# A change to a kernel

A Trainium2 kernel in Tile for eight cores. Each change is traced through the code before it is run; then its result is given, and at the end why.

## The inputs

From the reference program:

~~~python
D_MODEL = 1024
BATCH = 1
SEQ = 1024
DEPTH = 1
HEAD_DIM = 64
ROPE_THETA = 10000.0
EPS = 1e-6
ATTN_SCALE = HEAD_DIM ** -0.5
Q_BLOCK = 128
DSA_HEADS = 8
DSA_Q_RANK = 256
DSA_KV_RANK = 128
IDX_HEADS = 8
IDX_DIM = 64
IDX_SCALE = IDX_HEADS ** -0.5 * IDX_DIM ** -0.5
DSA_TOPK_MAX = 256
NSA_HEADS = 8
NSA_KV_HEADS = 2
NSA_GROUP = NSA_HEADS // NSA_KV_HEADS
CMP_BLOCK = 32
CMP_STRIDE = 16
SLC_BLOCK = 64
SLC_COUNT = 16
WINDOW = 512
FORCE_BONUS = 1e4
MIX_WIDTH = DSA_HEADS * HEAD_DIM + NSA_HEADS * HEAD_DIM
IN_SIZES = (DSA_Q_RANK, DSA_KV_RANK, IDX_DIM, IDX_HEADS,
            NSA_HEADS * HEAD_DIM, 3 * 2 * NSA_KV_HEADS * HEAD_DIM, NSA_HEADS * 3)
IN_WIDTH = sum(IN_SIZES)
MEM_LEN = 256
XATTN_HEADS = 4
XATTN_HEAD_DIM = 128
D_FF = 4 * D_MODEL
kernel_name = "hybrid_dsa_nsa_memory_block"
~~~

The reference program's inputs, by name, type and shape, before any split over the cores:

~~~text
x: bfloat16 [1, 1024, 1024]
mem: bfloat16 [1, 256, 1024]
norm1_g: bfloat16 [1, 1024]
w_in: bfloat16 [1, 1024, 1760]
dsa_cq_g: bfloat16 [1, 256]
dsa_ckv_g: bfloat16 [1, 128]
w_dsa_uq: bfloat16 [1, 256, 512]
w_dsa_ukv: bfloat16 [1, 128, 128]
w_idx_q: bfloat16 [1, 256, 512]
idx_k_ln_g: bfloat16 [1, 64]
idx_k_ln_b: bfloat16 [1, 64]
dsa_qn_g: bfloat16 [1, 64]
dsa_kn_g: bfloat16 [1, 64]
nsa_cmp_pe: bfloat16 [1, 2, 32, 64]
w_nsa_cmp: bfloat16 [1, 2, 32, 64, 64]
nsa_qn_g: bfloat16 [1, 64]
nsa_kn_g: bfloat16 [1, 3, 64]
w_out: bfloat16 [1, 1024, 1024]
norm2_g: bfloat16 [1, 1024]
mem_norm_g: bfloat16 [1, 1024]
w_xq: bfloat16 [1, 1024, 512]
w_xk: bfloat16 [1, 1024, 512]
w_xv: bfloat16 [1, 1024, 512]
xq_norm_g: bfloat16 [1, 128]
xk_norm_g: bfloat16 [1, 128]
w_xo: bfloat16 [1, 512, 1024]
norm3_g: bfloat16 [1, 1024]
w_ff_in: bfloat16 [1, 1024, 4096]
w_ff_out: bfloat16 [1, 4096, 1024]
~~~

## The kernel

This version passes the check below. Parts that the changes do not touch are left out, as marked.

~~~python
import numpy as np
import concourse.bass as bass
import concourse.tile as tile
from concourse import mybir
F32 = mybir.dt.float32
F16 = mybir.dt.float16
BF16 = mybir.dt.bfloat16
ALU = mybir.AluOpType
ACT = mybir.ActivationFunctionType
AX = mybir.AxisListType
NEG = -1.0e30
EPS = 1e-6
NITER = 12
NWARM = 8
ALLC = [list(range(8))]
def input_shard_spec():
    return {
        "mem": (None, "hbm", None),
        "w_xk": (None, None, ("core_a", "core_b")),
        "w_xv": (None, None, ("core_a", "core_b")),
    }
def _bf16(a):
    import ml_dtypes
    return np.ascontiguousarray(a, dtype=np.float32).astype(ml_dtypes.bfloat16)
def _tables():
    inv = (10000.0 ** (-np.arange(32) / 32)).astype(np.float32)
    def cs(pos):
        ang = pos.astype(np.float32)[:, None] * inv[None]
        c, s = np.cos(ang), np.sin(ang)
        return np.concatenate([c, c, -s, s], -1).astype(np.float32)
# ... lines 31 to 41 left out
    for c in range(8):
# ... lines 43 to 49 left out
        fm[c] = np.where(tk[None] <= (8 * i + c)[:, None, None], 0, NEG)
    core = np.concatenate([dm, wm, cm.reshape(8, 128, 504), fm.reshape(8, 128, 1024)], -1)
    rep = np.zeros((128, 8, 8, 16), np.float32)
    rept = np.zeros((128, 8, 128), np.float32)
# ... lines 54 to 59 left out
    sharedf = np.concatenate([np.eye(128, dtype=np.float32), ropec, np.broadcast_to(255.0 - np.arange(9, dtype=np.float32), (128, 9))], -1)
    return rope, _bf16(core), _bf16(shared), sharedf
def kernel(tc, ins, outs):
    nc = tc.nc
# ... lines 64 to 70 left out
    V, S, G, T, Y = nc.vector, nc.scalar, nc.gpsimd, nc.tensor, nc.sync
# ... lines 72 to 75 left out
    with tc.sbuf_pool(name="pp", bufs=1) as pp, tc.psum_pool(name="ps", bufs=1) as ps:
        cnt = [0]
        def P(shape, dt, name, pool=pp, tag=None, bufs=1):
            cnt[0] += 1
            return pool.tile(shape, dt, name=f"{name}_{cnt[0]}", tag=tag or f"{name}_{cnt[0]}", bufs=bufs)
        def PS(n, dt=F32, tag="a", bufs=2):
            cnt[0] += 1
            return ps.tile([128, n], dt, name=f"ps{tag}_{cnt[0]}", tag=f"ps{tag}", bufs=bufs)
        def row_bc(dst, ap1d, n, eng):
            eng.dma_start(out=dst, in_=ap1d.rearrange("(o n) -> o n", o=1).broadcast_to([128, n]))
# ... lines 86 to 89 left out
        gB = P([128, 2, 1024], BF16, "gB")
        idb = P([128, 128], BF16, "idb")
        idf = sharedf[:, 0:128]
        ropec = sharedf[:, 128:256]
# ... lines 94 to 99 left out
        MKV = P([128, 8, 256], F16, "MKV")
        xg = P([128, 2, 128], BF16, "xg")
        epsc = P([128, 1], F32, "epsc")
        V.memset(epsc[:], EPS)
        def rstd_of(ss, n, dim, pool, name, parts=128, newton=False):
            r = P([128, n], F32, name + "r", pool)
            if not newton:
# ... lines 107 to 124 left out
        w_in = P([128, 8, 1760], BF16, "w_in", ap, tag="win")
        core = P([128, 1784], BF16, "core", pb)
        rope = P([128, 128], F32, "rope", pb)
        g1 = P([128, 1024], BF16, "g1", ap)
        Y.dma_start(out=x_sb[:], in_=x_d.rearrange("(i c) d -> i c d", c=8)[:, bass.ds(pid, 1), :].rearrange("i c d -> i (c d)"))
        row_bc(g1[:], w["norm1_g"], 1024, S)
        S.dma_start(out=idb[:], in_=shared_d[:, 2048:2176])
        def w_in_load(a, b):
            Y.dma_start(out=w_in[:, :, a:b], in_=w["w_in"][:, a:b].rearrange("(k p) n -> p k n", p=128))
# ... lines 134 to 145 left out
        def gld(slot, ap1d, n=64):
            row_bc(hg[:, slot:slot + n // 64, :].rearrange("p a b -> p (a b)"), ap1d, n, G)
# ... lines 148 to 169 left out
        wxkv = m8[:, 2048:4096].rearrange("p (k n) -> p k n", k=8)
        dm, wm = core[:, 0:128], core[:, 128:256]
        fmm = core[:, 760:1784]
        ms_cm = tc.manual_schedule(engines={mybir.EngineType.PE, mybir.EngineType.DVE, mybir.EngineType.Activation, mybir.EngineType.Pool})
        ms_cm.__enter__()
# ... lines 175 to 178 left out
        for _ in range(NWARM):
            T.matmul(warm[:], onesb[:], wsrc, start=True, stop=True)
        V.tensor_copy(id16[:], idb[:])
        vrow = P([128, 5, 65], F16, "vrow", ap)
        G.memset(vrow[:], 1.0)
# ... lines 184 to 197 left out
        def x_tr(i, row, hf):
            xtp[i, hf] = PS(512, BF16, "a")
            for k in range(4):
                kk = 4 * hf + k
                T.transpose(xtp[i, hf][:, k * 128:(k + 1) * 128], row[:, kk * 128:(kk + 1) * 128], idb[:])
            S.copy(xT[i][:, 4 * hf:4 * hf + 4, :].rearrange("p a b -> p (a b)"), xtp[i, hf][:])
        for hf in range(2):
# ... lines 205 to 214 left out
        def proj_mm(ci, hls=(0, 1), ks=range(8)):
            a, b = chunks[ci]
            for hl in hls:
                for k in ks:
                    T.matmul(pj[ci][:, 0:b - a], xT[hl][:, k, :], w_in[:, k, a:b], start=(k == 0 and hl == 0), stop=(k == 7 and hl == 1))
        def proj_evac(ci, act):
            a, b = chunks[ci]
            if act:
                S.activation(proj[:, a:b], pj[ci][:, 0:b - a], ACT.Copy, scale=rs1[:, 0:1])
            else:
                V.tensor_scalar(proj[:, a:b], pj[ci][:, 0:b - a], rs1[:, 0:1], None, op0=ALU.mult)
        kvn = proj[:, 968:1736].rearrange("p (b k g d) -> p b k g d", b=3, k=2, g=2)
        def rope_apply(dst, src, n, eng, table, parts=128):
            c2 = table[0:parts, 0:64].unsqueeze(1).broadcast_to([parts, n, 64])
            en = "g" if eng is G else "v"
            t1 = P([128, n, 64], F32, "rp1", ap, tag=f"rp1{en}_{n}")
            t2 = P([128, n, 64], F32, "rp2", ap, tag=f"rp2{en}_{n}")
            eng.tensor_tensor(t1[0:parts], src, c2, op=ALU.mult)
            for half in range(2):
                s = table[0:parts, 64 + 32 * half:96 + 32 * half].unsqueeze(1).broadcast_to([parts, n, 32])
                eng.tensor_tensor(t2[0:parts, :, 32 * half:32 * half + 32], src[:, :, 32 - 32 * half:64 - 32 * half], s, op=ALU.mult)
            eng.tensor_tensor(dst, t1[0:parts], t2[0:parts], op=ALU.add)
        khl = P([128, 9, 2, 64], F16, "khl", ap)
        ktl = P([128, 10, 128], F16, "ktl", ap)
        KI = P([128, 8, 128], F16, "KI", ap)
        KR = P([128, 8, 5, 128], F16, "KR", ap)
        VG = P([128, 8, 5, 65], F16, "VG", pb)
        CP = P([128, 8, 256], F32, "CP", tag="wxB")
        KB = P([128, 5, 8, 8, 16], F16, "KB", pb)
# ... lines 244 to 268 left out
        proj_mm(0, (1,))
        proj_evac(0, False)
        S.activation(j2[:], proj[:, 0:256], ACT.Square, accum_out=st[:, 0:1])
        S.activation(j3[:], proj[:, 256:384], ACT.Square, accum_out=st[:, 1:2])
# ... lines 273 to 321 left out
        def q_proj(j):
            qp = PS(512, F32, "p", 4)
            n_ = 0
            for t in (cch, ccl):
                for k in range(2):
                    T.matmul(qp[:], t[:, k, :], w_uq[:, k, j * 512:(j + 1) * 512], start=(n_ == 0), stop=(n_ == 3))
                    n_ += 1
            return qp[:].rearrange("p (h d) -> p h d", h=8)
        def q_hilo(j, src, eng, hicopy):
            rope_apply(qr_[j], src, 8, eng, rope)
            hicopy(qh_[j][0], qr_[j].unsqueeze(2).broadcast_to([128, 8, 2, 64]))
            eng.tensor_tensor(qh_[j][1], qr_[j], qh_[j][0][:, :, 0], op=ALU.subtract)
        def q_tr(j, evs, tag="p", nb=4):
            pair = []
            for hl in range(2):
                tp = PS(1024, F16, tag, nb)
                n_ = 64 if hl else 128
                for h in range(8):
                    T.transpose(tp[0:n_, h * 128:(h + 1) * 128], qh_[j][1][:, h] if hl else qh_[j][0][:, h].rearrange("p a b -> p (a b)"), id16[:])
                dst = P([128, 8, 8, 16], F16, f"qT{j}{hl}", pb, tag=f"qT{j}{hl}")
                evs[hl](dst[0:n_], tp[0:n_].rearrange("p (h b q) -> p b h q", h=8, b=8))
                pair.append(dst[:].rearrange("p b h q -> p b (h q)"))
            qT[j] = pair
        qi_ps = q_proj(0)
        kvp = PS(512, F32, "p", 4)
        T.matmul(kvp[:, 0:128], cch[:, 2, :], w_ukv[:], start=True, stop=False)
        T.matmul(kvp[:, 0:128], ccl[:, 2, :], w_ukv[:], start=False, stop=True)
        kir = P([128, 1, 64], F32, "kir", ap, tag="kir")
        rope_apply(kir[:], ki[:], 1, G, rope)
# ... lines 351 to 373 left out
        cg_.wait_inc(s0, i0, acquire=[KI[:]])
        for t in (m8[0:1, 0:1], m8[0:1, 1024:1025], m8[0:1, 2048:2049], xg[0:1, 0, 0:1], core[0:1, 0:1], gB[0:1, 0, 0:1]):
            G.memset(t, 0.0)
        Y.dma_start(out=mem, in_=mem_d)
# ... lines 378 to 381 left out
        row_bc(xg[:, 0, :], w["xq_norm_g"], 128, Y)
        Y.dma_start(out=core[:], in_=core_d[bass.ds(pid, 1), :, :].rearrange("o p f -> (o p) f"))
        row_bc(gB[:, 0, :], w["norm2_g"], 1024, Y)
        row_bc(gB[:, 1, :], w["norm3_g"], 1024, Y)
        pep = PS(1024, BF16, "a")
        peT = P([64, 8], BF16, "peT", ap)
        T.transpose(pep[0:64, 0:8], pe_r[:], idb[0:8, 0:8])
        S.copy(peT[:], pep[0:64, 0:8])
        S.copy(kvs[:], kvp[:, 0:128])
# ... lines 391 to 410 left out
        def ix_qk(b):
            nk = 128 * (b + 1)
            sp = PS(1024, F32, "a")
            rl = P([128, 1024], F32, "rl", pb, tag="rl", bufs=2)
            for c0 in range(0, nk, 512):
                c1 = min(nk, c0 + 512)
                T.matmul(sp[:, c0:c1], qT[0][0][:, b, :], KIf[:, c0:c1], start=True, stop=False)
                T.matmul(sp[:, c0:c1], qT[0][1][0:64, b, :], KIf[0:64, c0:c1], start=False, stop=True)
            S.activation(rl[:, 0:nk], sp[:, 0:nk], ACT.Relu)
            rls[b] = rl
        def ix_sum(b):
            nk = 128 * (b + 1)
            for c0 in range(0, nk, 512):
                c1 = min(nk, c0 + 512)
                T.matmul(scp[c0 // 512][:, 0:c1 - c0], selw[:, b, :], rls[b][:, c0:c1], start=(b == 7), stop=(b == c0 // 128), skip_group_check=True)
        scp = [PS(512, F32, "p", 4) for _ in range(2)]
        ix_qk(7)
        ix_qk(6)
        cp = PS(512, F32, "p", 4)
        T.matmul(cp[0:63, 0:256], ones1[:, 0:63], csb[:].rearrange("p a b c -> p (a b c)"), start=True, stop=False, skip_group_check=True)
        for kv in range(2):
            for g in range(2):
                for j in range(4):
                    o_ = cp[0:63, kv * 128 + g * 64:kv * 128 + g * 64 + 64]
                    if kv == 0:
                        T.matmul(o_, ktl[:, 6 + g, j:j + 125:2], wcmp[:, 0, j, :], start=False, stop=(j == 3), skip_group_check=True)
                    else:
                        T.matmul(o_, ktl[0:64, 8 + g, j:j + 125:2], wcmp[0:64, 1, j, :], start=False, stop=(j == 3), skip_group_check=True)
        ix_sum(7)
        cpm = P([128, 256], F32, "cpm", ap, tag="cpm")
# ... lines 441 to 458 left out
        def lob(kind, b):
            return max(0, b - 4) if kind == "win" else 0
        negms = {k: P([128, 8], F16, f"negm_{k}", pb) for k in ("slc", "win", "dsa", "cmp")}
        KS = {"slc": [0, 1], "win": [2, 3], "dsa": [4]}
        ix_qk(5)
# ... lines 464 to 530 left out
        KL = [KL4[0:65, i] for i in range(4)] + [KL1[:]]
# ... lines 532 to 556 left out
        kch = P([128, 2, 2, 64], F16, "kch", ap)
        kcT = P([128, 2, 63], F16, "kcT", pb)
        kcL = P([65, 2, 63], F16, "kcL", ap)
        G.memset(kcL[64:65], 1.0)
        mb = P([128, 8, 128], BF16, "mb", pb)
        junk = mb[:].rearrange("p a b -> p (a b)")
        mid = P([128, 1], F32, "mid", pb)
        V.memset(mid[:], 0.0)
        cns = P([128, NITER], F32, "cns", pb)
        qn = qT[2]
        PTs, pvs, pvp = {}, {}, {}
        mrow_ps = PS(512, F32, "p", 4)
        def search(it, fill=None):
            half = 2.0 ** -(it + 1)
            cn = cns[:, it:it + 1]
            sg = P([128, 1], F32, "sg", pb, tag="sg")
            V.tensor_scalar(junk, s16[:], mid[:, 0:1], 0.0, op0=ALU.is_ge, op1=ALU.add, accum_out=cn)
            if fill:
                fill()
            V.tensor_scalar(sg[:], cn, 255.5, 0.5, op0=ALU.is_ge, op1=ALU.subtract)
            V.scalar_tensor_tensor(mid[:], sg[:], 2.0 * half, mid[:], op0=ALU.mult, op1=ALU.add)
        def max_pass(kind, b):
            q = qT[1] if kind == "dsa" else qT[2]
            ks = KS[kind]
            gw_ = 128 // len(ks)
            l0 = 128 * lob(kind, b)
            nk = 128 * (b + 1) - l0
            sp = PS(1024, F32, "a")
            for c0 in range(0, nk, 512):
                c1 = min(nk, c0 + 512)
                st_ = True
                if kind == "dsa":
                    T.matmul(sp[:, c0:c1], rep[:, b, :], mb[:].rearrange("p a b -> p (a b)")[:, l0 + c0:l0 + c1], start=True, stop=False, skip_group_check=True)
                    st_ = False
                elif kind == "win" and b >= 4 and c0 == 0:
                    T.matmul(sp[:, 0:128], idb[:], wm, start=True, stop=False, skip_group_check=True)
                    st_ = False
                if kind != "dsa" and c1 == nk:
                    T.matmul(sp[:, nk - 128:nk], idb[:], dm, start=st_, stop=False, skip_group_check=True)
                    st_ = False
                for gi, kslot in enumerate(ks):
                    T.matmul(sp[gw_ * gi:gw_ * (gi + 1), c0:c1], q[0][:, b, gw_ * gi:gw_ * (gi + 1)], KBv[:, kslot, l0 + c0:l0 + c1], start=st_, stop=True, skip_group_check=True)
            return lambda: V.tensor_reduce(negms[kind][:, b:b + 1], sp[:, 0:nk], axis=AX.X, op=ALU.max, negate=True)
        def row_pass(kind, bs):
            q = qT[1] if kind == "dsa" else qT[2]
            c0 = 128 * (bs[0] % 4)
            n = 128 * len(bs)
            mr = PS(512, F32, "p", 4) if kind == "cmp" else mrow_ps
            for j, b in enumerate(bs):
                T.matmul(mr[64:65, c0 + 128 * j:c0 + 128 * j + 128], negms[kind][:, b:b + 1], id16[:], start=True, stop=True, skip_group_check=True)
            S.copy(q[1][64:65, bs[0]:bs[0] + len(bs), :].rearrange("p b n -> p (b n)"), mr[64:65, c0:c0 + n])
        def keep_warm(n_):
            for _ in range(n_):
                T.matmul(mrow_ps[96:97, :], onesb[:, 0:1], fmm[:, 0:512], start=True, stop=True, skip_group_check=True)
        def st_tiles(kind, bp):
            bs = (2 * bp, 2 * bp + 1)
            pairs, singles = [], []
            for kb in range(lob(kind, bs[0]), bs[1] + 1):
                v = [b for b in bs if lob(kind, b) <= kb <= b]
                (pairs if len(v) == 2 else singles).append((kb, v))
            tiles, cur, n = [], [], 0
            for kb, v in pairs + singles:
                if n + len(v) > 4:
                    tiles.append(cur)
                    cur, n = [], 0
                cur.append((kb, v, n))
                n += len(v)
            tiles.append(cur)
            return tiles
        def st_pass(kind, tile_):
            dsa = kind == "dsa"
            q = qT[1] if dsa else qT[2]
            ks = KS[kind]
            gw_ = 128 // len(ks)
            tp = PS(512, F32, "p", 4)
            tpv = tp[:].rearrange("p (s n) -> p s n", s=4)
            pt = P([128, 4, 128], F16, "pt", ap, tag="pt", bufs=10)
            for kb, v, s0_ in tile_:
                nv = len(v)
                st_ = s0_ == 0
                if dsa:
                    T.matmul(tpv[:, s0_:s0_ + nv, :], mb[:, kb, :], rep[:, v[0]:v[0] + nv, :], start=st_, stop=False, skip_group_check=True)
                    st_ = False
                for hl in range(2):
                    for gi, kslot in enumerate(ks):
                        kst = KL[kslot][:, 128 * kb:128 * kb + 128] if hl else KBv[:, kslot, 128 * kb:128 * kb + 128]
                        T.matmul(tpv[:, s0_:s0_ + nv, gw_ * gi:gw_ * (gi + 1)], kst, q[hl][0:65 if hl else 128, v[0]:v[0] + nv, gw_ * gi:gw_ * (gi + 1)],
                                 start=st_, stop=(hl == 1 and gi == len(ks) - 1), skip_group_check=True)
                        st_ = False
                for jv, b in enumerate(v):
                    if not dsa and kb == b:
                        T.matmul(tpv[:, s0_ + jv, :], dm, idb[:], start=False, stop=True, skip_group_check=True)
                    elif kind == "win" and kb == b - 4:
                        T.matmul(tpv[:, s0_ + jv, :], wm, idb[:], start=False, stop=True, skip_group_check=True)
                    PTs[kind, b, kb] = (pt, s0_ + jv)
            n = tile_[-1][2] + len(tile_[-1][1])
            S.activation(pt[:, 0:n, :].rearrange("p b n -> p (b n)"), tp[:, 0:n * 128], ACT.Exp)
        def pv_pass(kind, b):
            ks = KS[kind]
            gw_ = 128 // len(ks)
            l0 = lob(kind, b)
            if (kind, b // 4) not in pvp:
                pvp[kind, b // 4] = PS(512, F32, "p", 4)
            pv = pvp[kind, b // 4]
            for gi in range(len(ks)):
                o_ = pv[gw_ * gi:gw_ * (gi + 1), (b % 4) * 65:(b % 4) * 65 + 65]
                for k in range(l0, b + 1):
                    pt, sl = PTs[kind, b, k]
                    T.matmul(o_, pt[:, sl, gw_ * gi:gw_ * (gi + 1)], VG[:, k, ks[gi], :], start=(k == l0), stop=(k == b))
            if b % 4 == 0 and kind != "dsa":
                pv_keep(kind, b // 4, pv)
        def pv_keep(kind, hb, pv):
            if kind not in pvs:
                pvs[kind] = P([128, 8, 65], F32, f"pvs_{kind}", pb)
            S.copy(pvs[kind][:, hb * 4:hb * 4 + 4, :].rearrange("p b c -> p (b c)"), pv[:, 0:260])
        def mem_kv():
            mkp = PS(512, F32, "p", 4)
            for k in range(8):
                T.matmul(mkp[:, 0:256], mT[:, k, :], wxkv[:, k, :], start=(k == 0), stop=(k == 7))
            S.activation(mkj[:], mkp[:, 0:128], ACT.Square, accum_out=mks[:])
            S.copy(mkv[:, 128:256], mkp[:, 128:256])
            rmk = rstd_of(mks[:], 1, 128, ap, "rmk")
            return lambda: V.scalar_tensor_tensor(mkn2[:], mkp[:, 0:128], rmk[:, 0:1], xgm[:], op0=ALU.mult, op1=ALU.mult)
        def mem_send():
            mkt = PS(1024, F16, "p", 4)
            T.transpose(mkt[:, 0:128], mkn2[:], id16[:])
            S.copy(mkv[:, 0:128], mkt[:, 0:128])
            with tc.collective(replica_groups=ALLC, shared_outs=[MKV[:]], sems=1) as cm_:
                (s4,) = cm_.sems
                i4 = cm_.remote_dma_broadcast_einops(MKV[:], mkv[:], remote_sem=s4, repeat="R p f -> S p R f")
                cm_.wait_inc(s4, i4, acquire=[MKV[:]])
        mkv = P([128, 256], F16, "mkv", ap)
        mks = P([128, 1], F32, "mks", ap)
        mkj = P([128, 128], F32, "mkj", ap)
        xgm = P([128, 128], F32, "xgm", ap)
        G.tensor_tensor(xgm[:], xg[:, 0, :], xg[:, 1, :], op=ALU.mult)
        G.tensor_scalar(xgm[:], xgm[:], float(128 ** -0.5), None, op0=ALU.mult)
        mkn2 = P([128, 128], F16, "mkn2", ap)
        sct = P([128, 1024], F32, "sct", pb, tag="rl", bufs=2)
        def pool_a():
            G.tensor_tensor(CP[0:63, 0:4], CP[0:63, 0:4], CP[0:63, 4:8], op=ALU.add)
            G.tensor_tensor(CP[0:63, 0:2], CP[0:63, 0:2], CP[0:63, 2:4], op=ALU.add)
            G.tensor_tensor(CP[0:63, 0], CP[0:63, 0], CP[0:63, 1], op=ALU.add)
            G.tensor_copy(vc[0:63, :, 0:64], CP[0:63, 0, 128:256].rearrange("p (g d) -> p g d", g=2))
        def pool_a2():
            for g in range(2):
                S.activation(kcs[0:63, g], kcr[:, g], ACT.Square, accum_out=kc2[0:63, g:g + 1])
            rkc = rstd_of(kc2[0:63], 2, 64, ap, "rkc", parts=63)
            G.tensor_tensor(kcn[0:63], kcr, rkc[0:63].unsqueeze(2).broadcast_to([63, 2, 64]), op=ALU.mult)
            G.tensor_tensor(kcn[0:63], kcn[0:63], hg[0:63, 0:1, :].broadcast_to([63, 2, 64]), op=ALU.mult)
            rope_apply(kcq[0:63], kcn[0:63], 2, G, ropec, parts=63)
            G.tensor_copy(kch[0:63, :, 0, :], kcq[0:63])
            G.tensor_tensor(kch[0:63, :, 1, :], kcq[0:63], kch[0:63, :, 0, :], op=ALU.subtract)
        qh1 = P([128, 2048], F16, "qh1", pb, tag="selw")
        qh_[1] = (qh1[:, 0:1024].rearrange("p (h b d) -> p h b d", h=8, b=2), qh1[:, 1024:1536].rearrange("p (h d) -> p h d", h=8))
        qr_[1] = P([128, 8, 64], F32, "qr1", pb, tag="KIv")[:]
        def pool_b():
            rq1 = rstd_of(qss[:, 0], 8, 64, pb, "rq1")
            G.tensor_tensor(qraw1[:], qraw1[:], rq1[:].unsqueeze(2).broadcast_to([128, 8, 64]), op=ALU.mult)
            G.tensor_tensor(qraw1[:], qraw1[:], hgs[:, 0:1, :].broadcast_to([128, 8, 64]), op=ALU.mult)
            rope_apply(qr_[1], qraw1[:], 8, G, rope)
            G.tensor_copy(qh_[1][0], qr_[1].unsqueeze(2).broadcast_to([128, 8, 2, 64]))
            G.tensor_tensor(qh_[1][1], qr_[1], qh_[1][0][:, :, 0], op=ALU.subtract)
        def pool_c():
            G.tensor_scalar(sct[:], tpos[:].rearrange("p a b c -> p (a b c)"), psc[:, 0:1], None, op0=ALU.mult)
            G.tensor_tensor(sct[:], sct[:], sc[:], op=ALU.add)
        def cmp_t():
            kcp = PS(1024, F16, "a")
            for g in range(2):
                T.transpose(kcp[:, g * 64:g * 64 + 63], kch[0:63, g].rearrange("p a b -> p (a b)"), id16[0:63, 0:63])
                S.copy(kcT[:, g, :], kcp[:, g * 64:g * 64 + 63])
                S.copy(kcL[0:64, g, :], kcp[0:64, g * 64:g * 64 + 63])
        def cmp_max():
            cs_ = PS(512, F32, "p", 4)
            csv = cs_[:, 0:504].rearrange("p (b n) -> p b n", b=8)
            T.matmul(cs_[:, 0:504], idb[:], core[:, 256:760], start=True, stop=False, skip_group_check=True)
            for b in range(8):
                for g in range(2):
                    T.matmul(csv[64 * g:64 * g + 64, b, :], qn[0][:, b, 64 * g:64 * g + 64], kcT[:, g, :], start=False, stop=True, skip_group_check=True)
            def red():
                cm32 = P([128, 8], F32, "cm32", ap)
                V.tensor_reduce(cm32[:], csv, axis=AX.X, op=ALU.max, negate=True)
                V.tensor_scalar(negms["cmp"][:], cm32[:], 60000.0, None, op0=ALU.min)
            return red
        def cmp_dg():
            row_pass("cmp", (0, 1, 2, 3))
            row_pass("cmp", (4, 5, 6, 7))
        PTc = P([128, 8, 128], F16, "PTc", pb, tag="qT01")
        def cmp_st():
            ctp = PS(1024, F32, "a")
            for b in range(8):
                o_ = ctp[0:63, b * 128:(b + 1) * 128]
                T.matmul(o_, core[:, 256 + 63 * b:256 + 63 * b + 63], idb[:], start=True, stop=False, skip_group_check=True)
                for g in range(2):
                    for hl in range(2):
                        T.matmul(o_[:, 64 * g:64 * g + 64], kcL[:, g, :] if hl else kcT[:, g, :], qn[hl][0:65 if hl else 128, b, 64 * g:64 * g + 64], start=False, stop=(hl == 1 and g == 1), skip_group_check=True)
            S.activation(PTc[0:63].rearrange("p a b -> p (a b)"), ctp[0:63, :], ACT.Exp)
        def cmp_pv():
            for hb in range(2):
                pv = PS(512, F32, "p", 4)
                for b in range(4 * hb, 4 * hb + 4):
                    for g in range(2):
                        T.matmul(pv[64 * g:64 * g + 64, (b % 4) * 65:(b % 4) * 65 + 65], PTc[0:63, b, 64 * g:64 * g + 64], vc[0:63, g, :], start=True, stop=True)
                pv_keep("cmp", hb, pv)
        y9 = P([128, 9], F32, "y9", pb)
        V.memset(y9[:], NEG)
        hi = P([128, 1], F32, "hi", pb)
        ch = P([128, 1], F32, "ch", pb)
        chs = P([128, NITER], F32, "chs", pb)
        los = P([128, 1], F32, "los", pb)
        thr = P([128, 1], F32, "thr", pb)
        half = 2.0 ** -NITER
        y = P([128, 1024], F32, "y", pb, tag="rl", bufs=2)
        def fin0():
            V.tensor_scalar(hi[:], mid[:], half, None, op0=ALU.add)
            V.scalar_tensor_tensor(chs[:], cns[:], 255.5, cns[:], op0=ALU.is_lt, op1=ALU.mult)
            V.tensor_scalar(los[:], mid[:], -half - 2.0 ** -10, 1.001, op0=ALU.add, op1=ALU.mult)
            V.tensor_scalar(junk, s16[:], hi[:, 0:1], -60000.0, op0=ALU.is_ge, op1=ALU.mult)
            V.tensor_reduce(ch[:], chs[:], axis=AX.X, op=ALU.max)
            V.tensor_tensor(los[:], los[:], amax[:], op=ALU.mult)
        def fin1():
            V.scalar_tensor_tensor(y[:], junk, 1.0e25, sct[:], op0=ALU.mult, op1=ALU.add)
            V.tensor_scalar(ch[:], ch[:], 247.0, None, op0=ALU.max)
        def fin2():
            V.max(y9[:, 0:8], y[:])
            V.tensor_scalar(y9[:], y9[:], los[:, 0:1], None, op0=ALU.max)
            V.scalar_tensor_tensor(y9[:], ix9, ch[:, 0:1], y9[:], op0=ALU.is_equal, op1=ALU.mult)
            V.tensor_reduce(thr[:], y9[:], axis=AX.X, op=ALU.add)
            V.tensor_scalar(junk, sct[:], thr[:, 0:1], NEG, op0=ALU.is_lt, op1=ALU.mult)
        On = P([128, 8, 64], F16, "On", pb)
        Od = P([128, 8, 64], F16, "Od", pb)
        oTn = P([128, 4, 8, 16], F16, "oTn", ap)
        oTd = P([128, 4, 8, 16], F16, "oTd", ap)
        id2 = id16[:].rearrange("p (k t i) -> p t k i", k=4, t=2)
        def o_tr(O, oT, b0, b1, cp):
            op_ = PS(512, F32, "p", 4)
            for b in range(b0, b1):
                for par in range(2):
                    T.matmul(op_[64 * par:64 * par + 64, (b - b0) * 64:(b - b0 + 1) * 64], O[:, b, :], id2[:, par], start=True, stop=True, skip_group_check=True)
            cp(oT[:, :, b0:b1, :], op_[:, 0:64 * (b1 - b0)].rearrange("p (b k i) -> p k b i", b=b1 - b0, k=4))
        def o_proj(oT, wo, last, nhs=(0, 1)):
            for nh in nhs:
                for k in range(4):
                    T.matmul(xpa[nh][:], oT[:, k].rearrange("p b i -> p (b i)"), wo[:, k, nh * 512:(nh + 1) * 512], start=False, stop=(last and k == 3), skip_group_check=True)
        def dsa_fin(hb):
            rec = P([128, 8], F32, "rec", ap, tag="rec", bufs=3)
            pvv = pvp["dsa", hb][:, 0:260].rearrange("p (b c) -> p b c", b=4)
            rs_ = slice(hb * 4, hb * 4 + 4)
            V.tensor_scalar(rec[:, rs_], pvv[:, :, 64], 1e-30, None, op0=ALU.max)
            V.reciprocal(rec[:, rs_], rec[:, rs_])
            V.tensor_tensor(Od[:, rs_, :], pvv[:, :, 0:64], rec[:, rs_].unsqueeze(2).broadcast_to([128, 4, 64]), op=ALU.mult)
        on = P([128, 8, 64], F32, "on", pb)
        gate = P([128, 8, 3], F32, "gate", pb)
        gsel = P([128, 8, 3, 8], F32, "gsel", ap)
        def gates():
            for b3 in range(3):
                G.tensor_tensor(gsel[:, :, b3, :], gps[:, :, b3:24:3], hm.unsqueeze(1).broadcast_to([128, 8, 8]), op=ALU.mult)
        def nsa_fin(br, kind):
            rec = P([128, 8], F32, "rec", ap, tag="rec", bufs=3)
            V.tensor_scalar(rec[:], pvs[kind][:, :, 64], 1e-30, None, op0=ALU.max)
            V.reciprocal(rec[:], rec[:])
            V.tensor_tensor(rec[:], rec[:], gate[:, :, br], op=ALU.mult)
            rb = rec[:].unsqueeze(2).broadcast_to([128, 8, 64])
            if br == 0:
                G.tensor_tensor(on[:], pvs[kind][:, :, 0:64], rb, op=ALU.mult)
            else:
                ont = P([128, 8, 64], F32, "ont", ap, tag="ont")
                G.tensor_tensor(ont[:], pvs[kind][:, :, 0:64], rb, op=ALU.mult)
                G.tensor_tensor(on[:] if br == 1 else On[:], on[:], ont[:], op=ALU.add)
        S.copy(mT[:].rearrange("p a b -> p (a b)"), mp[:])
        pool_a()
        dve = [lambda f, it=it: search(it, f) for it in range(NITER)]
        for f_ in (fin0, fin1, fin2):
            dve.append(lambda f, f_=f_: (f_(), f and f()))
        def tick(f=None, n_=1):
            for _ in range(n_):
                if dve:
                    dve.pop(0)(f)
                    f = None
            if f:
                f()
        def stream(pairs, hook, hook2):
            n_ = len(pairs)
            for i in range(n_ + 2):
                A = pairs[i] if i < n_ else None
                B = pairs[i - 1] if 1 <= i <= n_ else None
                C = pairs[i - 2] if i >= 2 else None
                bt = [] if B is None else ["cmp"] if B[0] == "cmp" else [(B[0], t) for t in st_tiles(*B)]
                def st_next():
                    if bt:
                        t = bt.pop(0)
                        cmp_st() if t == "cmp" else st_pass(*t)
                hook(i)
                if B:
                    if B[0] == "cmp":
                        cmp_dg()
                    else:
                        row_pass(B[0], (2 * B[1], 2 * B[1] + 1))
                if A and A[0] == "cmp":
                    cmp_t()
                    tick(cmp_max())
                elif A:
                    tick(max_pass(A[0], 2 * A[1] + 1), 2 if i in (1, 2) else 1)
                if i == 0:
                    tick(max_pass(A[0], 2 * A[1]))
                    keep_warm(8)
                if C and C[0] == "cmp":
                    cmp_pv()
                elif C:
                    pv_pass(C[0], 2 * C[1] + 1)
                st_next()
                st_next()
                if A and A[0] != "cmp" and i:
                    tick(max_pass(A[0], 2 * A[1]), 2 if i in (1, 2) else 1)
                keep_warm(1 if i in (4, 5) else 0)
                while bt:
                    st_next()
                if C and C[0] != "cmp":
                    pv_pass(C[0], 2 * C[1])
                hook2(i)
        xpa = None
        def hook(i):
            if i == 1:
                pool_a2()
                V.tensor_reduce(qss[:, 0], qsq1[:], axis=AX.X, op=ALU.add)
                gates()
                pool_c()
            if i == 2:
                pool_b()
                dve.insert(2, lambda f, g_=mem_kv(): (f and f(), g_()))
            if i == 4:
                V.tensor_reduce(gate[:], gsel[:], axis=AX.X, op=ALU.add)
                mem_send()
            if i == 6:
                q_tr(1, [S.copy, S.copy])
            if i == 9:
                assert not dve
                nsa_fin(0, "cmp")
            if i == 10:
                nsa_fin(1, "slc")
            if i == 11:
                nsa_fin(2, "win")
        def hook2(i):
            nonlocal xpa
            if i == 12:
                dsa_fin(1)
                xpa = [PS(512, F32, "a") for _ in range(2)]
                for nh in range(2):
                    T.matmul(xpa[nh][:], idb[:], x_sb[:, nh * 512:(nh + 1) * 512], start=True, stop=False, skip_group_check=True)
                o_tr(On, oTn, 0, 8, S.copy)
            if i == 13:
                o_tr(Od, oTd, 4, 8, S.copy)
                o_proj(oTn, won, False, (0,))
        stream([("slc", 3), ("slc", 2), ("slc", 1), ("slc", 0), ("cmp", 0), ("win", 3), ("win", 2), ("win", 1), ("win", 0),
                ("dsa", 3), ("dsa", 2), ("dsa", 1), ("dsa", 0)], hook, hook2)
        dsa_fin(0)
        o_proj(oTn, won, False, (1,))
        o_tr(Od, oTd, 0, 4, V.tensor_copy)
        o_proj(oTd, wod, True)
        W1.append(P([128, 4096], BF16, "W17", w1p, tag="W17"))
        Y.dma_start(out=W1[7][:], in_=w["w_ff_in"][896:1024, :])
        wxo = P([128, 4, 1024], BF16, "wxo", pp, tag="wxB")
        Y.dma_start(out=wxo[:], in_=w["w_xo"].rearrange("(k p) n -> p k n", p=128))
        pc_cm.__exit__(None, None, None)
        pb_cm.__exit__(None, None, None)
        with tc.sbuf_pool(name="mp", bufs=1, reuse_waits="tile") as mp_:
            W2 = P([128, 32, 1024], BF16, "W2", mp_)
            for k in range(4):
                Y.dma_start(out=W2[:, k * 8:(k + 1) * 8, :], in_=w["w_ff_out"][k * 1024:(k + 1) * 1024, :].rearrange("(a p) n -> p a n", p=128))
            def gain_T(src, gslot, name):
                hrow = P([128, 1024], F16, name + "h", mp_, tag="nh")
                hT = P([128, 8, 128], F16, name + "T", mp_)
                for nh in range(2):
                    V.tensor_tensor(hrow[:, nh * 512:(nh + 1) * 512], src[nh][:], gB[:, gslot, nh * 512:(nh + 1) * 512], op=ALU.mult)
                    tp = PS(512, F16, "p", 4)
                    for k in range(4):
                        kk_ = nh * 4 + k
                        T.transpose(tp[:, k * 128:(k + 1) * 128], hrow[:, kk_ * 128:(kk_ + 1) * 128], id16[:])
                    S.copy(hT[:, nh * 4:nh * 4 + 4, :].rearrange("p a b -> p (a b)"), tp[:])
                return hT
            def sumsq(src, name):
                j = P([128, 1024], BF16, name + "j", mp_, tag="nj")
                s_ = P([128, 2], F32, name + "s", mp_)
                for nh in range(2):
                    S.activation(j[:, nh * 512:(nh + 1) * 512], src[nh][:], ACT.Square, accum_out=s_[:, nh:nh + 1])
                return s_
            h2T = gain_T(xpa, 0, "h2")
            qps = PS(512, F32, "p", 4)
            for kh in range(2):
                for h in range(4):
                    for k in range(4 * kh, 4 * kh + 4):
                        T.matmul(qps[:, h * 128:(h + 1) * 128], wxq[:, k, h * 128:(h + 1) * 128], h2T[:, k, :], start=(k == 0 and h == 0), stop=(k == 7 and h == 3), skip_group_check=True)
            for nh in range(2):
                V.tensor_copy(x1[:, nh * 512:(nh + 1) * 512], xpa[nh][:])
            s2 = sumsq(xpa, "h2")
            qxT = P([128, 4, 128], F16, "qxT", mp_)
            S.copy(qxT[:].rearrange("p a b -> p (a b)"), qps[:])
            qsq_ = P([128, 4, 128], BF16, "qsq", mp_)
            V.tensor_tensor(s2[:, 0:1], s2[:, 0:1], s2[:, 1:2], op=ALU.add)
            V.tensor_scalar(s2[:, 0:1], s2[:, 0:1], EPS / 1024, EPS * EPS, op0=ALU.mult, op1=ALU.add)
            V.tensor_tensor(qsq_[:], qxT[:], qxT[:], op=ALU.mult)
            MKr = MKV[:].rearrange("p (h a) n -> p h a n", h=4)
            sx = [PS(512, F32, "p", 4) for _ in range(2)]
            for h in range(4):
                T.matmul(sx[h // 2][:, (h % 2) * 256:(h % 2 + 1) * 256], qxT[:, h, :], MKr[:, h, :, 0:128], start=True, stop=True)
            qsp = PS(512, F32, "p", 4)
            for h in range(4):
                T.matmul(qsp[:, h:h + 1], qsq_[:, h, :], onesb[:, 0:1], start=True, stop=True)
            rqx = P([128, 4], F32, "rqx", mp_)
            S.activation(rqx[:], qsp[:, 0:4], ACT.Ln, scale=1.0 / 128, bias=s2[:, 0:1])
            S.activation(rqx[:], rqx[:], ACT.Exp, scale=-0.5)
            nmx = P([128, 4], F32, "nmx", mp_)
            px = P([128, 4, 256], F16, "px", mp_)
            sm = P([128, 4], F32, "sm", mp_)
            pxT = P([128, 8, 128], F16, "pxT", mp_)
            oxT = P([128, 4, 128], F16, "oxT", mp_)
            for hp in range(2):
                hs = slice(2 * hp, 2 * hp + 2)
                V.tensor_reduce(nmx[:, hs], sx[hp][:].rearrange("p (h n) -> p h n", h=2), axis=AX.X, op=ALU.max, negate=True)
                V.tensor_tensor(nmx[:, hs], nmx[:, hs], rqx[:, hs], op=ALU.mult)
                for h in (2 * hp, 2 * hp + 1):
                    S.activation(px[:, h, :], sx[hp][:, (h % 2) * 256:(h % 2 + 1) * 256], ACT.Exp, bias=nmx[:, h:h + 1], scale=rqx[:, h:h + 1], accum_out=sm[:, h:h + 1])
            xpb = [PS(512, F32, "a") for _ in range(2)]
            for nh in range(2):
                T.matmul(xpb[nh][:], idf, x1[:, nh * 512:(nh + 1) * 512], start=True, stop=False, skip_group_check=True)
            for hp in range(2):
                hs = slice(2 * hp, 2 * hp + 2)
                V.reciprocal(sm[:, hs], sm[:, hs])
                for h in (2 * hp, 2 * hp + 1):
                    V.tensor_scalar(px[:, h, :], px[:, h, :], sm[:, h:h + 1], None, op0=ALU.mult)
                ppx = PS(512, F16, "p", 4)
                for h in range(2):
                    for a in range(2):
                        T.transpose(ppx[:, (h * 2 + a) * 128:(h * 2 + a + 1) * 128], px[:, 2 * hp + h, a * 128:(a + 1) * 128], id16[:])
                V.tensor_copy(pxT[:, 4 * hp:4 * hp + 4, :].rearrange("p a b -> p (a b)"), ppx[:])
            for hp in range(2):
                hs = slice(2 * hp, 2 * hp + 2)
                oxp = PS(512, F32, "p", 4)
                for h in range(2):
                    for a in range(2):
                        T.matmul(oxp[:, h * 128:(h + 1) * 128], MKr[:, 2 * hp + h, a, 128:256], pxT[:, 4 * hp + 2 * h + a, :], start=(a == 0), stop=(a == 1))
                S.copy(oxT[:, hs, :].rearrange("p a b -> p (a b)"), oxp[:, 0:256])
            for nh in range(2):
                for h in range(4):
                    T.matmul(xpb[nh][:], oxT[:, h, :], wxo[:, h, nh * 512:(nh + 1) * 512], start=False, stop=(h == 3), skip_group_check=True)
            h3T = gain_T(xpb, 1, "h3")
            x2 = P([128, 1024], F32, "x2", mp_)
            s3_ = sumsq(xpb, "h3")
            for nh in range(2):
                V.tensor_copy(x2[:, nh * 512:(nh + 1) * 512], xpb[nh][:])
            r3 = P([128, 1], F32, "r3", mp_)
            V.tensor_tensor(s3_[:, 0:1], s3_[:, 0:1], s3_[:, 1:2], op=ALU.add)
            V.tensor_scalar(s3_[:, 0:1], s3_[:, 0:1], 1.0 / 1024, EPS, op0=ALU.mult, op1=ALU.add)
            V.reciprocal(r3[:], s3_[:, 0:1])
            aT = P([128, 32, 128], BF16, "aT", mp_)
            for f4 in range(8):
                up = PS(512, F32, "p", 4)
                for f in range(4):
                    for k in range(8):
                        fo = (f4 * 4 + f) * 128
                        T.matmul(up[:, f * 128:(f + 1) * 128], W1[k][:, fo:fo + 128], h3T[:, k, :], start=(k == 0), stop=(k == 7))
                rr = P([128, 512], F16, "rr", mp_, tag=f"rr{f4 % 2}")
                S.activation(rr[:], up[:], ACT.Relu)
                V.tensor_tensor(aT[:, f4 * 4:f4 * 4 + 4, :].rearrange("p a b -> p (a b)"), rr[:], rr[:], op=ALU.mult)
            orow = P([128, 1024], BF16, "orow", mp_)
            outv = out[0].rearrange("(i r) d -> i r d", r=8)
            for ci, (a, b) in enumerate(((0, 256), (256, 512), (512, 768), (768, 1024))):
                oall = P([128, 8, b - a], BF16, "oall", tag=("wxA", "wxB")[ci]) if ci < 2 else P([128, 8, b - a], BF16, "oall", mp_)
                yp = PS(512, F32, "p", 4)
                for f in range(32):
                    T.matmul(yp[:, 0:b - a], aT[:, f, :], W2[:, f, a:b], start=(f == 0), stop=(f == 31))
                V.scalar_tensor_tensor(orow[:, a:b], yp[:, 0:b - a], r3[:, 0:1], x2[:, a:b], op0=ALU.mult, op1=ALU.add)
                with tc.collective(replica_groups=ALLC, shared_outs=[oall[:]], sems=1) as co:
                    (so,) = co.sems
                    io = co.remote_dma_broadcast_einops(oall[:], orow[:, a:b], remote_sem=so, repeat="R p f -> S p R f")
                    co.wait_inc(so, io, acquire=[oall[:]])
                Y.dma_start(out=outv[:, :, a:b], in_=oall[:])
            ms_cm.__exit__(None, None, None)
        w1_cm.__exit__(None, None, None)
~~~

## The check

Each version is built for the chip and then run in the instruction-level simulator with its race detector on. The run must end, and the outputs must be finite and agree with the reference within bounds. A version can fail by a data race, a semaphore race, a deadlock, NaN or inf, wrong values, a read of memory that it has not written, or a refusal by the build. The simulator fills memory that was never written with NaN and refuses most reads of bytes that still belong to an earlier tile. Tile gives a tile its slot at its first write; tiles of one tag take their slots in the order in which the code first writes them, while other ready work may be reordered; a deadlock over slots is found when the kernel is built. The race detector takes semaphore waits and drains, with what follows from them, as order. Queue order serves between TensorE's matmuls and transposes, except in the row-tile case below; on another engine it does not order a compute instruction's write after an earlier compute instruction's read, whatever the distance. It also counts as data races, when nothing orders them, two engines on one PSUM bank and 32-partition quadrant, reads included; two matmuls from different row tiles of one tiling mode into one bank and quadrant; and two Pool instructions in which different Q7 cores both read or both write the same 16 partitions, the cores being counted from each operand's start partition. A wait on an engine's compute instruction covers its earlier compute instructions. Most reads of SBUF or PSUM bytes last written under another tensor's name are refused, padding included.

## Change 1, to the kernel above

~~~diff
--- before.py
+++ after.py
@@ -746,10 +746,12 @@
             ctp = PS(1024, F32, "a")
             for b in range(8):
                 o_ = ctp[0:63, b * 128:(b + 1) * 128]
-                T.matmul(o_, core[:, 256 + 63 * b:256 + 63 * b + 63], idb[:], start=True, stop=False, skip_group_check=True)
+                T.matmul(o_, core[:, 256 + 63 * b:256 + 63 * b + 63], idb[:], start=(b % 4 == 0), stop=False, skip_group_check=True)
+            cv = ctp[0:63, :].rearrange("p (b n) -> p b n", b=8)
+            for b0 in (0, 4):
                 for g in range(2):
                     for hl in range(2):
-                        T.matmul(o_[:, 64 * g:64 * g + 64], kcL[:, g, :] if hl else kcT[:, g, :], qn[hl][0:65 if hl else 128, b, 64 * g:64 * g + 64], start=False, stop=(hl == 1 and g == 1), skip_group_check=True)
+                        T.matmul(cv[:, b0:b0 + 4, 64 * g:64 * g + 64], kcL[:, g, :] if hl else kcT[:, g, :], qn[hl][0:65 if hl else 128, b0:b0 + 4, 64 * g:64 * g + 64], start=False, stop=(hl == 1 and g == 1), skip_group_check=True)
             S.activation(PTc[0:63].rearrange("p a b -> p (a b)"), ctp[0:63, :], ACT.Exp)
         def cmp_pv():
             for hb in range(2):
@@ -847,19 +849,21 @@
                         t = bt.pop(0)
                         cmp_st() if t == "cmp" else st_pass(*t)
                 hook(i)
+                if A and A[0] == "cmp":
+                    cmp_t()
+                    tick(cmp_max())
+                elif A:
+                    tick(max_pass(A[0], 2 * A[1] + 1), 2 if i in (1, 2) else 1)
                 if B:
                     if B[0] == "cmp":
                         cmp_dg()
                     else:
                         row_pass(B[0], (2 * B[1], 2 * B[1] + 1))
-                if A and A[0] == "cmp":
-                    cmp_t()
-                    tick(cmp_max())
-                elif A:
-                    tick(max_pass(A[0], 2 * A[1] + 1), 2 if i in (1, 2) else 1)
                 if i == 0:
                     tick(max_pass(A[0], 2 * A[1]))
                     keep_warm(8)
+                if i in (3, 4, 5):
+                    keep_warm(2)
                 if C and C[0] == "cmp":
                     cmp_pv()
                 elif C:
@@ -868,7 +872,8 @@
                 st_next()
                 if A and A[0] != "cmp" and i:
                     tick(max_pass(A[0], 2 * A[1]), 2 if i in (1, 2) else 1)
-                keep_warm(1 if i in (4, 5) else 0)
+                if i in (3, 4, 5):
+                    keep_warm(2)
                 while bt:
                     st_next()
                 if C and C[0] != "cmp":
~~~

### Trace

1. The hunks, in order.
 - `cmp_st`, mask matmuls: `start=True` becomes `start=(b % 4 == 0)`. Touches `ctp`, tag "a".
 - `cmp_st`, score matmuls: 32 matmuls of 64 columns become 8 of 4×64 columns through `cv`; they read `kcL`, `kcT`, `qn`.
 - `stream`: `cmp_t`/`cmp_max` or the odd `max_pass` of A moves ahead of B's `cmp_dg`/`row_pass`. Touches "a" and "p" slots, `negms`, `mrow_ps`, and the `dve` list.
 - `stream`: `keep_warm(2)` at i = 3, 4, 5 after the row pass, and again in place of `keep_warm(1 if i in (4, 5) else 0)`. Touches `mrow_ps[96:97, :]`.

2. Does the mask survive with fewer starts? `ctp` is 1024 fp32, 4096 bytes per partition, two banks. Columns for b = 0..3 fill bank 0, and b = 4..7 fill bank 1. At b = 0 the start clears the written bits of bank 0 in quadrants 0 and 1, since M = 63. The Trainium skill's PSUM page states that a matmul without the flag overwrites where the bit is clear, so b = 1, 2, 3 overwrite stale contents. At b = 4 bank 1 is cleared likewise, and b = 7 overwrites columns 896..1023. No start follows inside either bank, so every bit is set when the scores arrive and they add.

3. Are the wide score matmuls legal and correctly aligned? For b0 = 0, g = 0 the output is 63 × 4 × 64, at columns 0..63, 128..191, 256..319, 384..447: 256 columns in one bank. For b0 = 4, g = 1 it ends at 4·128 + 3·128 + 128 = 1024, the end of bank 1. The moving operand `qn[hl][0:65 if hl else 128, b0:b0 + 4, 64 * g:64 * g + 64]` has the same 4×64 order, with K of 65 or 128 matching `kcL` [65, 2, 63] or `kcT` [128, 2, 63]. Each output element gets one hi and one lo product, as before. All start at partition 0, and K of 65 or 128 needs the full row height, so no second row tile enters the bank.

4. Is row 64 of `qn[1]` present for all four b? At i = 5 B is cmp; `cmp_dg()` runs `row_pass` for (0..3) and (4..7), and its `S.copy(q[1][64:65, ...])` writes all eight before `st_next()` emits `cmp_st`. `kcT` and `kcL` were filled by `cmp_t` at i = 4, with row 64 of `kcL` from its memset.

5. Does the moved max pass disturb what the row pass needs? At i = 1, A = slc 2 writes `negms["slc"]` column 5, while B = slc 3 reads columns 6 and 7, reduced at i = 0. At i = 4 `cmp_max` writes `negms["cmp"]`, and B = slc 0 reads columns 0 and 1 from i = 3. At i = 12 A = dsa 0 writes column 1, and B reads 2 and 3. Max passes use `q[0]` only, whereas the row pass writes row 64 of `q[1]`. The sets are disjoint.

6. Can the new order starve a slot? Each `max_pass` or `cmp_max` hands its reduction to `tick`, which emits it before returning; so no "a" tile or `cs_` is left open. For "p" at i = 2: `mrow_ps`, `mkp` (closed by the second tick call) and `pvp["slc", 1]` are open, leaving one slot for the score tiles, each closed by its Exp. At i = 4, `mrow_ps` and `cs_` are joined by none but the later `pvp["slc", 0]`; `mkt` was copied in the hook. At i = 5, `mrow_ps`, `pvp["slc", 0]` and the `mr` tiles fit in four. The next "a" tiles at i = 5 come after the reduced `sp`.

7. Is the tick count changed? Sixteen entries: 2, 4, 4, 2, 1, 2, then the last at i = 6, so `assert not dve` at 9 holds and `mb` is final before dsa reads it.

8. Do the added warm matmuls collide with the row copy? At i = 3 and 4 `row_pass` leaves ACT reading `mr[64:65, ...]`, quadrant 2, while `keep_warm` writes row 96, quadrant 3, of the same bank; at i = 5 `mr` is a "p" tile of its own, in another bank. The PSUM page reports different quadrants of one bank as clean, and the start flag clears only the quadrant written. Both use K = 128, so one row tile. Any tracker wait on that copy points to an earlier instruction. `fmm` and `onesb` were already read at i = 0; row 96 is never read.

9. Weighing: no fault was met. The riskiest access is the four-block accumulation into `cv`; it is closed by `start=(b % 4 == 0)`, one clear per bank ahead of all scores. `_tables` and `rstd_of` are partly left out but untouched by the diff. The forecast is that the version passes.

Verdict before the run: it passes the check (chance of passing: 94 in 100).

### Result

The version passed the check.

## Why change 1 passed

A near version produced NaN or inf:

~~~text
concourse.bass_interp.WorkerFailure: Worker process crashed during simulation: 1 (exit code 1), 2 (exit code 1), 3 (exit code 1), 4 (exit code 1), 5 (exit code 1), 6 (exit code 1), 7 (exit code 1), 8 (exit code 1)
Worker 1 raised bass_rust.NonfiniteError: dt.float32@psa_268_1244_set:[[1024, 63], [1, 1024]]_acted has 2331 nonfinite elements, 3.61328125%
(The other workers' errors are in this exception's `raised`, and on stderr.)
~~~

From that version to this one:

~~~diff
--- before.py
+++ after.py
@@ -747,5 +747,5 @@
             for b in range(8):
                 o_ = ctp[0:63, b * 128:(b + 1) * 128]
-                T.matmul(o_, core[:, 256 + 63 * b:256 + 63 * b + 63], idb[:], start=True, stop=False, skip_group_check=True)
+                T.matmul(o_, core[:, 256 + 63 * b:256 + 63 * b + 63], idb[:], start=(b % 4 == 0), stop=False, skip_group_check=True)
             cv = ctp[0:63, :].rearrange("p (b n) -> p b n", b=8)
             for b0 in (0, 4):
~~~

The place most likely to break is the compressed-branch mask in `cmp_st`. The change writes all eight mask blocks first and only then adds the scores, so a start flag on one block can undo its neighbours. The rule is on the Trainium skill's PSUM page: a first matmul clears the written bits over the whole 2 KiB bank in the quadrants it writes, and a matmul without the flag overwrites where the bit is clear. `start=(b % 4 == 0)` clears each bank once, at b = 0 and b = 4. Later masks set their own bits, and every score matmul adds.

The near version differs only in `start=True` there. After b = 3 and b = 7 only those blocks kept their bits, so the first scores into the other six overwrote the mask. Masked keys then entered Exp with a negated maximum taken over masked scores, capped at 60000, and likely overflowed. The message fits: the activated `psa` tile has 2331 of 63 × 1024 = 64512 elements nonfinite, 3.61 %. Which columns overflowed is not shown.

The kernel before the change could use `start=True` on every block because each block's scores followed its own mask before the next start.

On a chip. No chip run of this version is shown, and a pass in the simulator leaves that open.

The trace in hindsight. Step 2 decided it: one clear per bank, ahead of every score, and the near version's failure confirms that this flag carries the mask. Step 6 is false where it says that `mrow_ps` and `cs_` are "joined by none but the later `pvp["slc", 0]`": at i = 4 `st_pass` also takes "p" tiles for B = slc 0. No slot is lost, since the `cs_` reduction is emitted within `tick` before them and each score tile ends at its Exp. Step 8's K = 128 can be read from the print although the allocation of `onesb` is left out: the moving operand `fmm` is a slice of `core`, which has 128 partitions. The pass settles the doubts over slots at the build, and those over the reordered row and max passes in the simulator.

To carry over. When several matmul groups in one PSUM bank and quadrant are regrouped so that all first writes precede the accumulations, check that only the first write there carries the start flag.
